# A change to a kernel

A Trainium2 kernel in raw Bass. Each change is traced through the code before it is run; then its result is given, and at the end why.

## The inputs

From the reference program:

~~~python
D_MODEL = 1024
BATCH = 1
SEQ = 512
DEPTH = 1
D_MIX = 2 * D_MODEL
D_ATT = D_MIX // 2
ATT_HEAD_DIM = 64
ATT_HEADS = D_ATT // ATT_HEAD_DIM
ATT_STEPS = 128
DILATIONS = (1, 4, 16)
D_SSM = D_MIX - D_ATT
SSM_HEAD_DIM = 64
SSM_HEADS = D_SSM // SSM_HEAD_DIM
SSM_GROUPS = 2
SSM_STATE = 128
CONV_WIDTH = 4
CHUNK = 128
D_CONV = D_SSM + 2 * SSM_GROUPS * SSM_STATE
D_IN_PROJ = 4 * D_ATT + D_SSM + D_CONV + SSM_HEADS
SPLITS = (D_ATT, 2 * D_ATT, 3 * D_ATT, 4 * D_ATT, 4 * D_ATT + D_SSM, 4 * D_ATT + D_SSM + D_CONV)
NORM_EPS = 1e-5
N_MIXERS = 2
EPS = 1e-6
GDN_QK_HEADS = 8
GDN_V_HEADS = 16
GDN_HEAD_DIM = 128
GDN_CONV = 4
GDN_CHUNK = 64
GDN_QK_W = GDN_QK_HEADS * GDN_HEAD_DIM
GDN_V_W = GDN_V_HEADS * GDN_HEAD_DIM
GDN_CONV_W = 2 * GDN_QK_W + GDN_V_W
GDN_IN = GDN_CONV_W + GDN_V_W + 2 * GDN_V_HEADS
NSA_HEADS = 16
NSA_GROUPS = 4
NSA_HPG = NSA_HEADS // NSA_GROUPS
NSA_HEAD_DIM = 64
NSA_CMP_LEN = 32
NSA_CMP_STRIDE = 16
NSA_SLC_LEN = 64
NSA_TOP_K = 8
def setup_inputs(seed=0):
    out = dict(first_inputs(seed))
    for name, value in second_inputs(seed + 1).items():
        if name != "x":
            out[name + "_2"] = value
    return out
def setup_inputs(seed=0):
    import zlib
    import numpy as np
    out = dict(_drawn_inputs(seed))
    spreads = {}
    factors = {'conv_b': 3.586, 'ada_b_2': 5.19, 'gdn_norm_w_2': 3.151}
    for name, (base, spread) in spreads.items():
        noise = np.random.default_rng([zlib.crc32(name.encode()), seed]).standard_normal(out[name].shape)
        drawn = base * np.exp(spread * noise) if base else spread * noise
        out[name] = jnp.asarray(drawn.astype(out[name].dtype))
    for name, factor in factors.items():
        out[name] = (out[name] * factor).astype(out[name].dtype)
    return out
~~~

## The kernel

This version passes the check below. Parts that the changes do not touch are left out, as marked.

~~~python
from contextlib import ExitStack
import numpy as np
import concourse.bass as bass
from concourse import mybir
F32 = mybir.dt.float32
F32R = mybir.dt.float32r
ALU = mybir.AluOpType
ACT = mybir.ActivationFunctionType
P = 128
SEQ, D_MODEL = 512, 1024
TT = SEQ // P
KT = D_MODEL // P
HALF = KT // 2
COLS = 512
# ... lines 15 to 73 left out
class Own:
# ... lines 75 to 80 left out
    def wait(self, n=None):
        self.eng.wait_ge(self.sem, self.base + (self.n if n is None else n))
def three_products(nc, out, w_hi, w_lo, x_hi, x_lo, first, last):
    nc.tensor.matmul(out, w_hi, x_hi, start=first, stop=False, skip_group_check=True)
    nc.tensor.matmul(out, w_hi, x_lo, start=False, stop=False, skip_group_check=True)
    return nc.tensor.matmul(out, w_lo, x_hi, start=False, stop=last, skip_group_check=True)
def build(nc, a):
    ctx = ExitStack()
    with ctx:
# ... lines 90 to 94 left out
        resid = sb("resid", [P, TT, D_MODEL])
        modc = sb("modc", [P, 3 * KT])
        row_f = sb("row_f", [P, TT])
# ... lines 98 to 182 left out
class WeightStream:
# ... lines 184 to 191 left out
    def load_ahead(sp, ahead, to, w, order=(0, 1)):
        for s in order:
            sp.dma_start(to[s], w[:, HALF * s:HALF * (s + 1), 0:COLS]).then_inc(ahead[s], 16)
# ... lines 195 to 210 left out
    def channels(self, pe, n, par, banks, x_hi, x_lo, banks_free):
        pe.wait_ge(banks_free, n + 1)
        for s in range(2):
            self.wait_unit(pe, s, n)
            for e in range(4):
                for kk in range(HALF):
                    k = HALF * s + kk
                    cols = slice(e * P, (e + 1) * P)
# ... lines 219 to 232 left out
class Halves:
    def __init__(self):
        self.parts = []
    def __getitem__(self, at):
        p, k, cols = at
        return self.parts[k // HALF][p, k % HALF, cols]
class StepSizes:
# ... lines 240 to 254 left out
    def exponentials(self, act):
        act.wait_ge(self.abs_ok, 1)
        self.nc.scalar.activation(self.soft[:, 2], self.soft[:, 1], ACT.Exp, scale=-1.0).then_inc(self.exp_ok, 1)
# ... lines 258 to 285 left out
def projections1(nc, a, ahead, split, raw, masks, small, cond, resid, qk, vals, tok, xbc, dt, adt, bias_in, pool_dmas):
# ... lines 287 to 292 left out
    with ctx:
# ... lines 294 to 306 left out
        ps = ctx.psum("ps1", [P, 8, COLS], F32)
# ... lines 308 to 330 left out
        def _(sp):
# ... lines 332 to 358 left out
            for h, to in enumerate(early_bias(resid)):
                sp.dma_start(to, a["att_bias"][h]).then_inc(bias_in[h], 16)
        @block.scalar
        def _(act):
            def high_x(i):
                ks = slice(KP * i, KP * (i + 1))
# ... lines 365 to 412 left out
            for j in range(B_Z):
# ... lines 414 to 417 left out
                read_out(N_Z + j, (N_Z + j) % 2, tok[:, :, j * COLS:(j + 1) * COLS], ACT.Silu)
# ... lines 419 to 429 left out
        def _(dve):
            nc.vector.memset(zeros, 0.0).then_inc(zeros_ok, 1)
            dve.sem_inc(w.lo_ready, 2)
            def low_x(i):
                ks = slice(KP * i, KP * (i + 1))
# ... lines 435 to 452 left out
            def modulate(m):
# ... lines 454 to 456 left out
                if k:
                    dve.wait_ge(mod_step, m - 1)
                    ins = nc.vector.scalar_tensor_tensor(out=acc, in0=rows, scalar=cond[:, k:k + 1], in1=acc,
                                                         op0=ALU.mult, op1=ALU.add)
# ... lines 461 to 481 left out
        def _(pe):
            pe.sem_inc(w.units_used, 2)
            pe.sem_inc(banks_free, 1)
            def steps_part(s):
                for k in range(HALF * s, HALF * (s + 1)):
                    if k % KP == 0:
                        pe.wait_ge(x_lo_ok, k // KP + 1)
                    mm = three_products(nc, ps[0:SSM_HEADS, 7, :], wdt_hi[:, k, :], wdt_lo[:, k, :], x_hi[:, k, :],
# ... lines 490 to 498 left out
            for part in (x_hi, x_lo):
                for e in range(4):
                    for kk in range(HALF):
                        nc.tensor.matmul(ps[:, e, :], w.hi[0][:, kk, e * P:(e + 1) * P], part[:, kk, :],
                                         start=part is x_hi and kk == 0, stop=False, skip_group_check=True)
            w.wait_unit(pe, 0, 0)
            for e in range(4):
                for kk in range(HALF):
# ... lines 507 to 511 left out
            for e in range(4):
                for kk in range(HALF):
                    k = HALF + kk
                    cols = slice(e * P, (e + 1) * P)
                    mm = three_products(nc, ps[:, e, :], w.hi[1][:, kk, cols], w.lo[1][:, kk, cols],
# ... lines 517 to 533 left out
def attention(nc, a, ahead, mix_in, raw, m_g, resid, masks, qk, vals, tok, bias_in):
    ctx = Phase(nc, "attention")
    with ctx:
        sb, sem = ctx.sb, ctx.sem
        ident = masks[:, IDENT, :]
        bias = early_bias(resid) + [resid[:, 0, SEQ * i:SEQ * (i + 1)] for i in range(2)]
# ... lines 540 to 584 left out
        def _(pe):
            def scores(p):
                for n, (x, qt) in enumerate(ORDER):
# ... lines 588 to 592 left out
                    rows = slice(64 * x, 64 * x + 64)
# ... lines 594 to 631 left out
        def _(dve):
            def add_bias(h, tiles):
# ... lines 634 to 637 left out
                for qt in tiles:
# ... lines 639 to 641 left out
                    nc.vector.tensor_tensor_reduce(
                        probs[:, h % 4, at:at + keys], score_bank(h % 2, qt), bias[h % 4][:, SEQ - keys:SEQ],
                        -QK_SCALE, 3e38, ALU.add, ALU.min, negmax[:, h % 4, qt:qt + 1]).then_inc(biased, 1)
# ... lines 645 to 650 left out
            def finish(h):
                x = h % 2
                dve.wait_ge(valued, h + 1)
                sums = ps_o[:, x, 0:65 * TT].rearrange("p (t c) -> p t c", c=65)
                nc.vector.reciprocal(recip[:, x, :], sums[:, :, HD]).then_inc(recip_ok, 1)
                dve.wait_ge(recip_ok, h + 1)
                for qt in range(TT):
                    y = tok[:, qt, h * HD:(h + 1) * HD]
                    nc.vector.scalar_tensor_tensor(out=y, in0=sums[:, qt, 0:HD], scalar=recip[:, x, qt:qt + 1], in1=y,
# ... lines 660 to 676 left out
        def _(act):
            def exponentials(h, tiles):
                for qt in tiles:
# ... lines 680 to 682 left out
                    nc.scalar.activation(probs[:, h % 4, at:at + keys], probs[:, h % 4, at:at + keys], ACT.Exp,
                                         scale=-1.0, bias=negmax[:, h % 4, qt:qt + 1]).then_inc(exped, 1)
# ... lines 685 to 705 left out
def scan_and_output(nc, a, ahead, wba, wba_in, mix_in, split, raw, att_f, m_g, masks, small, resid, row_f, tok, xbc, dt, adt, modc,
# ... lines 707 to 713 left out
    OUT_UNITS = ((0, 0), (0, 4), (1, 0), (1, 4), (0, 8), (0, 12), (1, 8), (1, 12))
# ... lines 715 to 717 left out
    with ctx:
# ... lines 719 to 721 left out
        m_hi = sb("m_hi", [P, KT, SEQ], F32R)
        m_lo = sb("m_lo", [P, KT, SEQ], F32R)
# ... lines 724 to 734 left out
        row_g = sb("row_g", [P, D_MODEL])
        row_b = sb("row_b", [P, D_MODEL])
        junk = sb("junk", [P, D_MODEL])
# ... lines 738 to 743 left out
        mod_acc = xbc[:].rearrange("p a b -> p (a b)")[:, 0:3 * D_MODEL]
        ps = ctx.psum("ps", [P, 8, COLS], F32)
# ... lines 746 to 757 left out
        acc_made, added = sem("acc_made"), sem("added")
        sum_ok = sem("sum_ok")
# ... lines 760 to 767 left out
        def heads_of(g):
            return slice(g * HPG, (g + 1) * HPG)
# ... lines 770 to 774 left out
        def _(sp):
            def load_unit(u):
                half, k = OUT_UNITS[u]
                sp.wait_ge(w.lo_ready, u - 1)
                sp.dma_start(raw[u % 2][:], w_v[:, k:k + HALF, half * COLS:(half + 1) * COLS]).then_inc(w.landed[u % 2], 16)
            sp.dma_start(resid[:], a["x"].rearrange("(t p) d -> p t d", p=P)).then_inc(rows_in, 16)
            sp.dma_start(row_g[:], a["ln_g"].partition_broadcast(P)).then_inc(rows_in, 16)
            sp.dma_start(row_b[:], a["ln_b"].partition_broadcast(P)).then_inc(rows_in, 16)
# ... lines 783 to 797 left out
        def _(pe):
            pe.sem_inc(w.units_used, 2)
            def turn(e):
                bank = 7 - e % 4 if e < KT else e % 4
                if e % KT >= 4:
                    pe.wait_ge(m_lo_ok, e - 3)
                for t in range(TT):
                    tr = nc.tensor.transpose(ps[:, bank, t * P:(t + 1) * P], tok[:, t, e * P:(e + 1) * P], ident)
# ... lines 806 to 847 left out
            def unit_tile(u, t, bank, first, last, lows=False):
                s, k0 = u % 2, OUT_UNITS[u][1]
                rows = slice(t * P, (t + 1) * P)
                for kk in range(HALF):
# ... lines 852 to 854 left out
                    mm = three_products(nc, ps[:, bank, :], m_hi[:, k, rows], m_lo[:, k, rows],
                                        w.hi[s][:, kk, :], w.lo[s][:, kk, :], first and kk == 0, last and kk == HALF - 1)
                return mm
            def group(i, parts=(0, 1)):
                n, t = divmod(i, TT)
                if i:
                    pe.wait_ge(added, i)
                for x in parts:
                    u = 2 * n + x
                    pe.wait_ge(w.lo_ready, u + 1)
                    if i == 0:
                        pe.wait_ge(m_lo_ok, KT if x else HALF + 1)
# ... lines 867 to 869 left out
                    elif x:
                        mm.then_inc(acc_made, 1)
            flat = adt[:].rearrange("p c h -> p (c h)")
            for n, mask in enumerate((upper, below, ones)):
# ... lines 874 to 893 left out
            for t in range(TT):
                if t == TT - 1:
                    pe.wait_ge(added, GROUPS)
# ... lines 897 to 903 left out
            for t in range(TT):
                mm = unit_tile(5, t, 4 + t, False, True)
                if t < TT - 1:
                    mm.then_inc(acc_made, 1)
# ... lines 908 to 912 left out
            for t in range(TT):
# ... lines 914 to 917 left out
                unit_tile(7, t, t, False, True).then_inc(acc_made, 1)
            pe.wait_ge(mod_in, 16)
            pe.wait_ge(added, GROUPS + 1)
# ... lines 921 to 924 left out
        def _(act):
            def round_unit(u):
                w.round(act, u % 2, u // 2)
            def high(e):
                act.wait_ge(turned, e + 1)
                bank = 7 - e % 4 if e < KT else e % 4
                nc.scalar.activation(m_hi[:, slot_of(e), :], ps[:, bank, :], ACT.Identity, scale=m_g[:, e:e + 1]).then_inc(m_hi_ok, 1)
# ... lines 932 to 946 left out
            def squares(c):
                act.wait_ge(z_ok, G * (c + 1))
                act.wait_ge(sum_ok, TT + c)
                nc.scalar.activation(junk[:], tok[:, c, D_MODEL:], ACT.Square, accum_out=sumsq[:, c:c + 1]).then_inc(sum_ok, 1)
# ... lines 951 to 962 left out
            for t in range(TT):
                if t:
                    act.wait_ge(sum_ok, t)
                nc.scalar.activation(junk[:], tok[:, t, 0:D_MODEL], ACT.Square, accum_out=att_f[:, t:t + 1]).then_inc(sum_ok, 1)
# ... lines 967 to 982 left out
            for t in range(TT):
# ... lines 984 to 988 left out
                act.wait_ge(sum_ok, 2 * TT + t)
                nc.scalar.activation(junk[:], resid[:, t, :], ACT.Square, accum_out=row_f[:, t:t + 1])\
                    .then_inc(sum_ok, 1)
                if t:
                    act.wait_ge(factor_ok, ROW_FACTOR[t - 1])
                    nc.scalar.activation(tok[:, t - 1, 0:D_MODEL], resid[:, t - 1, :], ACT.Copy, scale=row_f[:, t - 1:t])
        @block.gpsimd
        def _(pool):
            nc.gpsimd.memset(half_neg[:], -0.5).then_inc(pool_step, 1)
            steps = 1
            def rsqrt(values, of, scale, eps):
                nonlocal steps
                pool.wait_ge(pool_step, steps)
                nc.gpsimd.tensor_scalar(values, of, scale, eps, ALU.mult, ALU.add).then_inc(pool_step, 1)
# ... lines 1003 to 1020 left out
            for s in range(STEPS):
# ... lines 1022 to 1024 left out
                if s == 1:
                    pool.wait_ge(sum_ok, TT)
                    rsqrt(att_f[:], att_f[:], ALPHA ** 2 / D_MODEL, ALPHA ** 2 * EPS1)
            pool.wait_ge(sum_ok, 2 * TT)
            rsqrt(sumsq[:], sumsq[:], ALPHA ** 2 / D_MODEL, ALPHA ** 2 * EPS1)
# ... lines 1030 to 1032 left out
            def last_factor(t):
                pool.wait_ge(sum_ok, 2 * TT + t + 1)
                rsqrt(row_f[:, t:t + 1], row_f[:, t:t + 1], 1.0 / D_MODEL, EPS2)
# ... lines 1036 to 1041 left out
        def _(dve):
# ... lines 1043 to 1045 left out
            def low(e):
                dve.wait_ge(m_hi_ok, e + 1)
                bank = 7 - e % 4 if e < KT else e % 4
                nc.vector.scalar_tensor_tensor(out=m_lo[:, slot_of(e), :], in0=ps[:, bank, :], scalar=m_g[:, e:e + 1],
                                               in1=m_hi[:, slot_of(e), :], op0=ALU.mult, op1=ALU.subtract).then_inc(m_lo_ok, 1)
# ... lines 1051 to 1073 left out
            def outputs(s):
# ... lines 1075 to 1086 left out
                if c:
                    own.wait(y_step)
                    own.did(nc.vector.tensor_tensor(y[:], ps_yd, y[:], ALU.add))
                    y_step = own.n
                if s < FIRST:
                    dve.wait_ge(st_made, s + 1)
                    if c:
                        own.wait(state_step)
                        nc.vector.tensor_tensor(state[:, g], ps_st, state[:, g], ALU.add).then_inc(st_ok, 1)
# ... lines 1096 to 1100 left out
                own.did(nc.vector.tensor_tensor(y[:], y[:] if c else ps_yd, xs_tok[:, g], ALU.add))
                z = tok[:, c, D_MODEL + g * GW:D_MODEL + (g + 1) * GW].rearrange("p (h e) -> p h e", e=HD)
                own.wait()
                nc.vector.tensor_tensor(z, y[:], z, ALU.mult).then_inc(z_ok, 1)
            def add(half, t, bank, factor):
                x = resid[:, t, half * COLS:(half + 1) * COLS]
                nc.vector.scalar_tensor_tensor(out=x, in0=ps[:, bank, :], scalar=factor[:, t:t + 1], in1=x,
                                               op0=ALU.mult, op1=ALU.add).then_inc(added, 1)
            def add_group(i):
# ... lines 1110 to 1113 left out
                if t < TT - 1:
                    dve.wait_ge(acc_made, (TT - 1) * n + t + 1)
                else:
                    dve.wait_ge(w.units_used, 2 + 2 * (n + 1))
                add(n, t, ACC, att_f)
            def half_stats(half, t):
                own.did(nc.vector.bn_stats(stats[:, t, half, :], resid[:, t, half * COLS:(half + 1) * COLS]))
# ... lines 1121 to 1153 left out
            for t in range(TT):
                if t < TT - 1:
                    dve.wait_ge(acc_made, 2 * (TT - 1) + t + 1)
                else:
                    dve.wait_ge(w.units_used, 8)
                dve.wait_ge(added, t + 1)
                add(0, t, 4 + t, sumsq)
            rest(7)
            for t in range(TT):
                dve.wait_ge(added, GROUPS + t + 1)
                half_stats(0, t)
            def before_factor(t):
                dve.wait_ge(acc_made, 3 * (TT - 1) + t + 1)
                dve.wait_ge(added, TT + t + 1)
                add(1, t, t, sumsq)
                dve.wait_ge(added, GROUPS + TT + t + 1)
# ... lines 1170 to 1174 left out
                own.did(nc.vector.scalar_tensor_tensor(out=resid[:, t, :], in0=resid[:, t, :],
# ... lines 1176 to 1178 left out
            def after_factor(t, step):
                dve.wait_ge(factor_ok, LAYER_FACTOR[t])
                own.wait(step)
                nc.vector.scalar_tensor_tensor(out=resid[:, t, :], in0=resid[:, t, :], scalar=ln_f[:, t:t + 1],
                                               in1=row_b[:], op0=ALU.mult, op1=ALU.add).then_inc(normed, 1)
# ... lines 1184 to 1189 left out
            own.did(nc.vector.tensor_tensor(modc[:], ps[:, 4, 0:3 * KT], mod_b[:], ALU.add))
            own.wait()
            nc.vector.scalar_tensor_tensor(out=gain[:], in0=modc[:, KT:2 * KT], scalar=1.0, in1=g_col[:],
                                           op0=ALU.add, op1=ALU.mult)
def second_mixer(nc, a, ahead, wba, wba_in, split, raw, masks, resid, row_f, modc, gain, small, z):
# ... lines 1195 to 1197 left out
    B_CONV, B_Z, N_BA = D_CONV2 // COLS, D_Z2 // COLS, 2 * V_HEADS
    NB, HB = 2, 4
    ctx = Phase(nc, "mixer2")
    with ctx:
# ... lines 1202 to 1204 left out
        with ExitStack() as last:
            w3 = [last.enter_context(nc.sbuf_tensor(f"mixer2_w3_{n}", [P, HALF, COLS], F32R)) for n in ("hi", "lo")]
# ... lines 1207 to 1235 left out
        half = sb("half", [P, 2, HB * TT])
        sums = sb("sums", [P, 2, 2, TT])
        ms = sb("ms", [P, 2, TT])
        rs = sb("rs", [P, 2, 2, TT])
        pre, acc, soft, rows = spare_buffers(resid)
# ... lines 1241 to 1246 left out
        h_hi.parts.append(sb("ha_hi", [P, HALF, SEQ], F32R))
        h_lo.parts.append(sb("ha_lo", [P, HALF, SEQ], F32R))
        with ExitStack() as early:
            h_hi.parts.append(early.enter_context(nc.sbuf_tensor("mixer2_hb_hi", [P, HALF, SEQ], F32R)))
            h_lo.parts.append(early.enter_context(nc.sbuf_tensor("mixer2_hb_lo", [P, HALF, SEQ], F32R)))
# ... lines 1252 to 1256 left out
        S = sb("S", [P, 2, P])
        junk = sb("junk", [P, 2, P])
        xn = z[:, :, 0:D_MODEL]
# ... lines 1260 to 1262 left out
        C = resid[:].rearrange("p t (m c) -> p (t m) c", c=P)
# ... lines 1264 to 1270 left out
        Cf, Uf = space_t[:, 0], space_t[:, 1]
        steps, E = es[:, 0], es[:, 1]
        O = [flat(es[:, s]).rearrange("p (h c e) -> p h c e", h=2, c=TT) for s in range(2)]
        vr = [vr_all[:, s] for s in range(2)]
        vst = flat(raw[1][:])[:, 0:2 * SEQ].rearrange("p (h t) -> p h t", h=2)
        vr_first = flat(raw[1][:])[:, 2 * SEQ:].rearrange("p (h c e) -> p h c e", h=2, c=TT)
# ... lines 1277 to 1283 stand in the diff
        ps = ctx.psum("ps", [P, 8, COLS])
        Z_BANKS = (0, 1) * 4 + (6, 7, 2, 3, 4, 5, 0, 1)
        Y_BANKS = (1, 0, 6, 7, 2, 3, 1, 0)
        psA, psZ = ps[:, 2:4, :], ps[:, 4:6, :]
        psK, psO, psW = (ps[:, b, :].rearrange("p (n c) -> p n c", c=P) for b in (0, 6, 7))
        x1_out = sem("x1_out")
        xn_ok = sem("xn_ok")
# ... lines 1291 to 1308 left out
        pool_s = sem("pool_s")
# ... lines 1310 to 1345 left out
        wo_hi = sem("wo_hi")
        wo_lo = [sem(f"wo_lo{s}") for s in range(3)]
        yp_half, yp_made, yp_out = sem("yp_half"), sem("yp_made"), sem("yp_out")
        b_used = sem("b_used")
        acc_made = sem("acc_made")
        gate_in, gate_made, gate_out = sem("gate_in"), sem("gate_made"), sem("gate_out")
        part_ok = sem("part_ok")
# ... lines 1353 to 1358 stand in the diff
        OUT_LO = [w.lo[0], w.lo[1], w3[1]]
        block = ctx.enter_context(nc.Block())
        def out_count(v, place):
            return sum(OUT_UNITS[n][place] == OUT_UNITS[v][place] for n in range(v + 1))
        def out_rest(engine, queue, v):
            slot, r = OUT_UNITS[v][:2]
            queue.wait_ge(wo_hi, v + 1)
            engine.tensor_tensor(OUT_LO[slot][:], raw[r][:], OUT_HI[slot][:], ALU.subtract).then_inc(wo_lo[slot], 1)
# ... lines 1367 to 1378 left out
        UP, LOW = slice(0, 64), slice(64, P)
# ... lines 1380 to 1389 left out
        def _(sp):
            def load(n):
                for s in range(2):
                    w.load(sp, s, n, w_in[:, HALF * s:HALF * (s + 1), n * COLS:(n + 1) * COLS])
# ... lines 1394 to 1403 left out
            def load_out(v):
                _, r, k, half = OUT_UNITS[v]
                sp.dma_start(raw[r][:], w_out[:, k:k + HALF, half * COLS:(half + 1) * COLS]).then_inc(wo_in[r], 16)
            sp.dma_start(a["x1"].rearrange("(t p) d -> p t d", p=P), resid[:]).then_inc(x1_out, 16)
# ... lines 1408 to 1482 left out
            sp.wait_ge(ux_ok, 2 * NB * HB)
            sp.dma_start(row_g, a["final_g"].partition_broadcast(P)).then_inc(row_g_in, 16)
            sp.wait_ge(v_made, NB * HB * 4)
            sp.dma_start(resid[:], a["x1"].rearrange("(t p) d -> p t d", p=P)).then_inc(x_in, 16)
            out = a["out"].rearrange("(t p) d -> p t d", p=P)
            for t in range(TT - 1):
                sp.wait_ge(last_ok, t + 1)
                sp.dma_start(out[:, t, :], resid[:, t, :]).then_inc(out_s, 16)
            for n in range(2):
                cols = slice(n * COLS, (n + 1) * COLS)
                sp.wait_ge(last_ok, TT + n)
                sp.dma_start(out[:, TT - 1, cols], resid[:, TT - 1, cols]).then_inc(out_s, 16)
            sp.wait_ge(out_s, 16 * (TT + 1))
        @block.tensor
        def _(pe):
# ... lines 1498 to 1509 left out
            for s in range(2):
                w.wait_unit(pe, s, 0)
                for e in range(4):
                    for kk in range(HALF):
                        k = HALF * s + kk
                        cols = slice(e * P, (e + 1) * P)
# ... lines 1516 to 1519 left out
                        mm = three_products(nc, ps[:, e, :], w.hi[s][:, kk, cols], w.lo[s][:, kk, cols],
                                            h_hi[:, k, :], h_lo[:, k, :], k == 0, k == KT - 1)
                mm.then_inc(w.units_used, 1)
                if s == 0:
                    pe.wait_ge(low_ok, KT)
                    pe.wait_ge(ba_split, 2)
                    for k in range(KT):
                        mm = three_products(nc, ps[0:N_BA, 7, :], wba_hi[:, k, :], wba_lo[:, k, :], h_hi[:, k, :],
# ... lines 1528 to 1538 left out
            for n, mask in enumerate((upper, below, ones)):
                mm = nc.tensor.matmul(psA[:, 0, n * P:n * P + TT * V_HEADS], mask, flat(g[:]), start=True, stop=True)
            mm.then_inc(sums_ok, 1)
            def z_triple(u, half, kk):
                n, t = divmod(u, TT)
                rows_t = slice(t * P, (t + 1) * P)
# ... lines 1545 to 1557 left out
                k = HALF * half + kk
                mm = three_products(nc, ps[:, Z_BANKS[u], :], h_hi[:, k, rows_t], h_lo[:, k, rows_t],
                                    w.hi[half][:, kk, :], w.lo[half][:, kk, :], k == 0, k == KT - 1)
                if kk == HALF - 1:
# ... lines 1562 to 1565 left out
            def z_unit(v, half):
                for kk in range(HALF):
# ... lines 1568 to 1571 left out
            def build(i, j):
                slot = j % 2
                pe.wait_ge(st_in[slot], i * 128 + 32 * (j // 2 + 1))
# ... lines 1575 to 1582 left out
                for x, bank in enumerate((psO, psW)):
                    for c in range(TT):
                        tr = nc.tensor.transpose(bank[:, c, :], st[:, slot, x, c * P:(c + 1) * P], ident)
# ... lines 1586 to 1590 left out
                for c in range(TT):
                    cols = slice(c * P, (c + 1) * P)
                    for x in range(2):
                        mm = nc.tensor.matmul(psA[:, 1 - x, cols], st[:, slot, 1, cols], st[:, slot, x, cols],
# ... lines 1595 to 1617 left out
            def double(i, j, kind, lv, grp):
                bank = psZ if kind == "Z" else psA
# ... lines 1620 to 1636 left out
                for c in range(TT):
                    m = 4 * grp + c
                    out = bank[:, grp, c * P:(c + 1) * P]
# ... lines 1640 to 1650 left out
            def chunk_products(i, j, c, fill):
                slot, cols = j % 2, slice(c * P, (c + 1) * P)
                if c:
                    pe.wait_ge(s_ok, at(i, 5, j, S_COUNT[c]))
                    nc.tensor.matmul(flat(psK[:, 0:2, :]), st[:, slot, 1, cols], flat(S[:]), start=True, stop=True)\
                        .then_inc(ks_made, 1)
                    pe.wait_ge(o_ok, at(i, 4, j, c))
                    nc.tensor.matmul(flat(psO[:, 0:2, :]), st[:, slot, 0, cols], flat(S[:]), start=True, stop=True)\
                        .then_inc(qs_made, 1)
                else:
                    pe.wait_ge(st_in[slot], i * 128 + 32 * (j // 2 + 3))
# ... lines 1662 to 1669 left out
                for h in range(2):
                    rhs = R[:, h, :] if c else values_of(i, j)[:, h, 0, :]
                    mm = nc.tensor.matmul(psW[:, h, :], U[slot][:, 4 * h + c, :], rhs, start=True, stop=True)
# ... lines 1673 to 1688 left out
            def turn_m(e, bank):
                pe.wait_ge(z_ok, 8 * (e // 2 + 1))
                for t in range(TT):
                    tr = nc.tensor.transpose(ps[:, bank, t * P:(t + 1) * P], z[:, t, e * P:(e + 1) * P], ident)
                tr.then_inc(m_turned, 1)
            def y_triple(v, half, kk):
                n, t = divmod(v, TT)
                rows_t = slice(t * P, (t + 1) * P)
                k = HALF * half + kk
# ... lines 1698 to 1713 left out
                mm = three_products(nc, ps[:, Y_BANKS[v], :], m_hi[:, k, rows_t], m_lo[:, k, rows_t],
                                    w.hi[half][:, kk, :], w.lo[half][:, kk, :], k == 0, k == KT - 1)
                if kk == HALF - 1:
# ... lines 1717 to 1719 left out
                        mm.then_inc(yp_half, 1)
            def y_unit(v, half):
                for kk in range(HALF):
                    y_triple(v, half, kk)
            def y_pair(u, half):
                for v in (u, u + 1):
# ... lines 1726 to 1737 stand in the diff
                pe.wait_ge(gate_in, 1)
                nc.tensor.matmul(ps[:, 1, :], ones, diag[:, b * COLS:(b + 1) * COLS], start=True, stop=True)\
                    .then_inc(gate_made, 1)
            FIRST = [(8, 0), (9, 0), (10, 0), (8, 1), (9, 1), (11, 0), (10, 1), (11, 1)] +\
                    [(8 + n % HALF, n // HALF) for n in range(2 * HALF, TT * HALF)]
            def last_fill(n):
# ... lines 1744 to 1750 left out
                if n >= 5:
                    k, t = FIRST[n - 5]
                    pe.wait_ge(m_lo_ok, 9 + max(k - 8, t))
                    out_triple(0, k, t)
# ... lines 1755 to 1770 left out
            for i in range(NB):
# ... lines 1772 to 1822 left out
            for k, t in FIRST[11:]:
                mm = out_triple(0, k, t)
# ... lines 1825 to 1827 left out
            for t in range(TT):
                for k in (12, 13):
                    out_triple(0, k, t)
            for e in (14, 15):
                turn_m(e, 15 - e)
            pe.wait_ge(heads_out, NB)
            pe.wait_ge(wo_lo[0], 4)
            for t in range(TT):
                if t == 2:
                    pe.wait_ge(m_lo_ok, 16)
                for k in range(8, 12):
                    out_triple(1, k, t)
            for t in range(TT):
                for k in (14, 15):
# ... lines 1842 to 1850 stand in the diff
            act.dma_start(masks2[:], a["masks2"]).then_inc(consts_in, 16)
            act.sem_inc(w.hi_ready, 1)
            for e in range(KT):
                act.wait_ge(h_turned, e + 1)
                nc.scalar.activation(h_hi[:, e, :], ps[:, 4 + e % 4, :], ACT.Identity, scale=gain[:, e:e + 1],
                                     bias=modc[:, e:e + 1]).then_inc(high_ok, 1)
            w.round(act, 1, 0)
            act.wait_ge(wba_in, 16)
# ... lines 1859 to 1870 left out
            nc.scalar.activation(beta[:], ba[:, :, 0:V_HEADS], ACT.Exp, scale=-1.0).then_inc(beta_step, 1)
# ... lines 1872 to 1874 left out
            def evacuate_z(u):
                n, t = divmod(u, TT)
                act.wait_ge(zp_made, u + 1)
                nc.scalar.activation(z[:, t, n * COLS:(n + 1) * COLS], ps[:, Z_BANKS[u], :], ACT.Silu).then_inc(zp_out, 1)
# ... lines 1879 to 1903 left out
            def squares(i, j):
# ... lines 1905 to 1907 left out
                for bank, to in ((psO, ssq), (psW, ssk)):
                    for c in range(TT):
                        nc.scalar.activation(bank[:, c, :], bank[:, c, :], ACT.Square, accum_out=to[:, j, c:c + 1])\
# ... lines 1911 to 1917 left out
            def compact(i, j):
                act.wait_ge(c_ok, at(i, 1, j, 1))
                for r in range(4):
                    rows_r = slice(32 * r, 32 * r + 32)
                    nc.scalar.activation(Cc[rows_r, 8 * j:8 * j + 8, :], C[rows_r, 8 * j:8 * j + 8, rows_r], ACT.Copy)\
                        .then_inc(cc_ok, 1)
            def evacuate(i, j, kind, lv, grp):
                q = 2 * lv + grp + 1
                ms4 = slice(4 * grp, 4 * grp + 4)
# ... lines 1927 to 1940 left out
            def out_squares(i, j, c):
# ... lines 1942 to 1944 left out
                for h in range(2):
                    nc.scalar.activation(junk[:, h, :], O[j % 2][:, h, c, :], ACT.Square, scale=P ** -0.5,
                                         accum_out=sums[:, j % 2, h, c:c + 1]).then_inc(osq_ok, 1)
            def high(e, bank):
                act.wait_ge(m_turned, e + 1)
                nc.scalar.activation(m_hi[:, e % 8, :], ps[:, bank, :], ACT.Identity, scale=m_g[:, e:e + 1])\
                    .then_inc(m_hi_ok, 1)
            def round_out(v, done, count):
                slot, r = OUT_UNITS[v][:2]
                act.wait_ge(wo_in[r], 16 * out_count(v, 1))
                act.wait_ge(done, count)
                nc.scalar.activation(OUT_HI[slot][:], raw[r][:], ACT.Copy).then_inc(wo_hi, 1)
            def evacuate_y(u):
                n, t = divmod(u, TT)
                act.wait_ge(yp_made, u + 1)
                nc.scalar.activation(partial[:, t, n * COLS:(n + 1) * COLS], ps[:, Y_BANKS[u], :], ACT.Copy).then_inc(yp_out, 1)
            def gate_out_half(b):
                act.wait_ge(gate_made, b + 1)
                nc.scalar.activation(row_b[:, b * COLS:(b + 1) * COLS], ps[:, 1, :], ACT.Copy).then_inc(gate_out, 1)
            def chunk_part(i, j, c, fill):
                if c:
                    act.wait_ge(qs_made, at(i, 3, j, c))
                    act.wait_ge(o_ok, at(i, 4, j, c))
                    for h in range(2):
                        nc.scalar.activation(qt[:, h, :], psO[:, h, :], ACT.Copy,
                                             scale=dsel[:, 0, 2 * j + h, c:c + 1]).then_inc(qt_ok, 1)
# ... lines 1971 to 2009 left out
            for i in range(NB):
# ... lines 2011 to 2066 left out
                out_squares(i, HB - 1, TT - 1)
            act.wait_ge(heads_out, NB)
            for e in (12, 13):
                high(e, 13 - e)
            round_out(6, b_used, 1)
            round_out(7, o_made, NB * HB * TT)
            for e in (14, 15):
# ... lines 2074 to 2086 stand in the diff
                nc.gpsimd.memset(half[:, n, :], e).then_inc(pool_s, 1)
            pool.wait_ge(pool_s, 2)
            def log_decay_steps(i, j):
                if j:
                    pool.wait_ge(seg_made, at(i, 1, j - 1, 1))
                gs = gsel[:, 2 * j:2 * j + 2, :].rearrange("p h c -> p (h c)")
                nc.gpsimd.tensor_tensor(steps, upper.unsqueeze(1).broadcast_to([P, 8, P]),
                                        gs.unsqueeze(2).broadcast_to([P, 8, P]), ALU.mult).then_inc(steps_ok, 1)
            def expand(i, j, compact, full, done):
                for grp in range(2):
                    if done is tx_ok:
                        pool.wait_ge(v_made, at(i, 4, j - 1, 2 + grp + 1))
                    expand_group(nc.gpsimd, j, grp, compact, full, done)
            def norm_factor(i, j):
                pool.wait_ge(osq_ok, at(i, 8, j, 8))
                nc.gpsimd.tensor_tensor(ms[:], sums[:, j % 2], qe[:, j, :].unsqueeze(1).broadcast_to([P, 2, TT]),
                                        ALU.add).then_inc(pool_s, 1)
                pool.wait_ge(pool_s, at(i, 1, j, 3))
# ... lines 2105 to 2118 left out
            def add_partial(t):
                if t:
                    pool.wait_ge(part_ok, 2 * t)
                nc.gpsimd.tensor_tensor(gated, partial[:, t, :], row_b, ALU.mult).then_inc(part_ok, 1)
                pool.wait_ge(part_ok, 2 * t + 1)
                nc.gpsimd.tensor_tensor(resid[:, t, :], resid[:, t, :], gated, ALU.add).then_inc(part_ok, 1)
# ... lines 2125 to 2134 left out
            for i in range(NB):
# ... lines 2136 to 2160 left out
                else:
# ... lines 2162 to 2164 left out
                    pool.wait_ge(z_ok, 8 * (NB * HB - 1))
                    for t in range(3):
                        add_partial(t)
                gate_heads(i, HB - 1)
                norm_factor(i, HB - 1)
                finish(i, HB - 1)
            add_partial(3)
            out_rest(nc.gpsimd, pool, 7)
            for t in range(TT):
# ... lines 2174 to 2185 stand in the diff
            own = Own(dve, own_s)
            dve.sem_inc(w.lo_ready, 2)
            nc.vector.tensor_scalar(xn[:, TT - 1, :], resid[:, TT - 1, :], row_f[:, TT - 1:TT], None, ALU.mult).then_inc(xn_ok, 1)
            w.rest(nc.vector, dve, 0, 0)
            for e in range(KT):
                dve.wait_ge(high_ok, e + 1)
                nc.vector.scalar_tensor_tensor(out=h[:, e, :], in0=ps[:, 4 + e % 4, :], scalar=gain[:, e:e + 1],
                                               in1=h_hi[:, e, :], op0=ALU.mult, op1=ALU.subtract).then_inc(h_ok, 1)
                dve.wait_ge(h_ok, e + 1)
                nc.vector.tensor_scalar(h_lo[:, e, :], h[:, e, :], modc[:, e:e + 1], None, ALU.add).then_inc(low_ok, 1)
# ... lines 2196 to 2209 left out
            def select(i):
# ... lines 2211 to 2215 left out
                heads = slice(i * (2 * HB), (i + 1) * (2 * HB))
# ... lines 2217 to 2219 left out
            for b in range(B_CONV):
# ... lines 2221 to 2225 left out
                if b == 1:
                    soft_steps.finish(dve).then_inc(g_ok, 1)
                    dve.wait_ge(beta_step, 1)
                    nc.vector.tensor_scalar(beta[:], beta[:], 1.0, None, ALU.add).then_inc(beta_step, 1)
# ... lines 2230 to 2232 left out
            def select_decays(i):
# ... lines 2234 to 2236 left out
                heads = slice(i * (2 * HB), (i + 1) * (2 * HB))
# ... lines 2238 to 2240 left out
            def scale_kq(i, j):
                dve.wait_ge(sq_ok, at(i, 8, j, 8))
                nc.vector.tensor_scalar(kss[:, j, :], ssk[:, j, :], EPS2, None, ALU.add).then_inc(kss_ok, 1)
# ... lines 2244 to 2270 left out
            def factors(i):
                nc.vector.tensor_scalar(qe[:], ssq[:], EPS2, P * EPS2, ALU.add, ALU.mult).then_inc(scales_ok, 1)
# ... lines 2273 to 2277 left out
            def invert_32(i, beside):
# ... lines 2279 to 2283 left out
                for s in range(31):
                    if s in beside:
                        beside[s]()
                    later, rows_s = slice(s + 1, 32), s + 1
# ... lines 2288 to 2293 left out
                    own.did(nc.vector.tensor_tensor(ud[:, later, 0:rows_s], ud[:, later, 0:rows_s], t, ALU.add))
# ... lines 2295 to 2316 left out
            def chunk_part(i, j, c, fill):
                slot = j % 2
# ... lines 2319 to 2336 left out
                if c < TT - 1:
# ... lines 2338 to 2340 left out
                    if c:
                        dve.wait_ge(s_ok, at(i, 5, j, S_COUNT[c]))
                        for h in range(2):
                            nc.vector.scalar_tensor_tensor(out=S[:, h, :], in0=S[:, h, :],
                                                           scalar=dsel[:, 2, 2 * j + h, c:c + 1], in1=psK[:, 2 + h, :],
                                                           op0=ALU.mult, op1=ALU.add).then_inc(s_ok, 1)
# ... lines 2347 to 2350 left out
                out = O[slot][:, :, c, :]
                if c == 0 and j >= 2:
                    dve.wait_ge(z_gated, at(i, 1, j - 2, 1))
                if c:
                    dve.wait_ge(qt_ok, at(i, 6, j, 2 * c))
                    nc.vector.tensor_tensor(out, psO[:, 2:4, :], qt[:], ALU.add).then_inc(o_ok, 1)
# ... lines 2357 to 2359 left out
            def low(e, bank):
                dve.wait_ge(m_hi_ok, e + 1)
                nc.vector.scalar_tensor_tensor(out=m_lo[:, e % 8, :], in0=ps[:, bank, :], scalar=m_g[:, e:e + 1],
                                               in1=m_hi[:, e % 8, :], op0=ALU.mult, op1=ALU.subtract).then_inc(m_lo_ok, 1)
# ... lines 2364 to 2406 left out
            for i in range(NB):
# ... lines 2408 to 2411 left out
            def finish_row(t, halves=1):
# ... lines 2413 to 2415 left out
                for n in range(halves):
                    cols = slice(n * D_MODEL // halves, (n + 1) * D_MODEL // halves)
                    nc.vector.scalar_tensor_tensor(out=resid[:, t, cols], in0=resid[:, t, cols], scalar=row_f[:, t:t + 1],
                                                   in1=row_g[:, cols], op0=ALU.mult, op1=ALU.mult).then_inc(last_ok, 1)
            def add_gated(x, y, gate, n):
                own.did(nc.vector.tensor_tensor(scratch[1][:, 0:n], y, gate, ALU.mult))
                own.wait()
# ... lines 2423 to 2429 stand in the diff
                    if half_n == 0:
                        dve.wait_ge(part_ok, 2 * (t + 1))
                    add_gated(resid[:, t, cols], ps[:, (2, 3, 4, 5, 6, 7, 0, 1)[TT * half_n + t], :], row_b[:, cols], COLS)\
# ... lines 2433 to 2438 stand in the diff
    import numpy as _np
    import concourse.bacc as _bacc
    from concourse.bass_utils import run_bass_kernel_spmd as _run
    nc = _bacc.Bacc("TRN2", target_bir_lowering=False, num_devices=1)
    f = {k: _np.ascontiguousarray(v) for k, v in inputs.items()}
    def by_channel(v):
        return _np.ascontiguousarray(v.reshape(-1, P).T)
# ... lines 2446 to 2472 left out
    a["x1"] = nc.dram_tensor("x1_kept", (SEQ, D_MODEL), F32, kind="Internal").ap()
    a["mod"] = nc.dram_tensor("mod_kept", (P, 2, MOD_COLS), F32, kind="Internal").ap()
    a["qkv"] = nc.dram_tensor("qkv_kept", (D_CONV2 // P, P, SEQ), F32, kind="Internal").ap()
    a["out"] = nc.dram_tensor("out_0", (1, SEQ, D_MODEL), F32, kind="ExternalOutput").ap()[0]
# ... lines 2477 to 2479 left out
~~~

## The check

Each version is built for the chip and then run in the instruction-level simulator with its race detector on. The run must end, and the outputs must be finite and agree with the reference within bounds. A version can fail by a data race, a semaphore race, a deadlock, NaN or inf, wrong values, a read of memory that it has not written, or a refusal by the build. The simulator fills memory that was never written with NaN and refuses most reads of bytes that still belong to an earlier tile.

## Change 1, to the kernel above

~~~diff
--- before.py
+++ after.py
@@ -1277,7 +1277,7 @@
         m_hi, m_lo = h_hi, h_lo
         partial = z[:, :, 0:D_MODEL]
         gated = flat(es[:, 0])
-        halves = sums[:, :, 0, :]
+        halves, last_sum = sums[:, :, 0, :], sums[:, 0, 1, TT - 1:TT]
         row_g, row_b = flat(Uc[:]), flat(Tc[:])
         diag = space_t[:, 0, 0:D_MODEL]
         scratch = [flat(ktok[:].rearrange("p j c e -> p (j c) e"))[:, D_MODEL * n:D_MODEL * (n + 1)] for n in range(2)]
@@ -1353,6 +1353,7 @@
         added, sum_ok, factor_ok, last_ok = sem("added"), sem("sum_ok"), sem("factor_ok"), sem("last_ok")
         out_s = sem("out_s")
         S_COUNT = (0, 1, 3, 5)
+        QUARTERS = (slice(0, COLS // 2), slice(COLS // 2, COLS))
         OUT_UNITS = ((0, 0, 0, 0), (1, 0, 4, 0), (0, 0, 0, 1), (1, 1, 4, 1),
                      (0, 0, 8, 0), (1, 0, 12, 0), (0, 0, 8, 1), (2, 1, 12, 1))
         OUT_HI = [w.hi[0], w.hi[1], w3[0]]
@@ -1726,12 +1727,12 @@
                     y_unit(v, half)
             def out_bank(half, t):
                 return (2, 3, 4, 5, 6, 7, 0, 1)[TT * half + t]
-            def out_triple(half, k, t):
+            def out_triple(half, k, t, cols=slice(0, COLS)):
                 v = 4 + 2 * half + (k - 8) // HALF
                 slot = OUT_UNITS[v][0]
                 rows_t = slice(t * P, (t + 1) * P)
-                return three_products(nc, ps[:, out_bank(half, t), :], m_hi[:, k - 8, rows_t], m_lo[:, k - 8, rows_t],
-                                      OUT_HI[slot][:, k % HALF, :], OUT_LO[slot][:, k % HALF, :], k == 8, k == 15)
+                return three_products(nc, ps[:, out_bank(half, t), cols], m_hi[:, k - 8, rows_t], m_lo[:, k - 8, rows_t],
+                                      OUT_HI[slot][:, k % HALF, cols], OUT_LO[slot][:, k % HALF, cols], k == 8, k == 15)
             def gate_row(b):
                 if b:
                     pe.wait_ge(gate_out, b)
@@ -1842,9 +1843,13 @@
                     mm = out_triple(0, k, t)
                 mm.then_inc(acc_made, 1)
             pe.wait_ge(wo_lo[2], 1)
-            for t in range(TT):
+            for t in range(TT - 1):
                 for k in range(12, 16):
                     mm = out_triple(1, k, t)
+                mm.then_inc(acc_made, 1)
+            for cols in QUARTERS:
+                for k in range(12, 16):
+                    mm = out_triple(1, k, TT - 1, cols)
                 mm.then_inc(acc_made, 1)
         @block.scalar
         def _(act):
@@ -2074,13 +2079,19 @@
                 high(e, 15 - e)
             for half_n in range(2):
                 cols = slice(half_n * COLS, (half_n + 1) * COLS)
-                for t in range(TT):
+                for t in range(TT - half_n):
                     n = TT * half_n + t
                     act.wait_ge(added, n + 1)
                     if n:
                         act.wait_ge(sum_ok, n)
                     nc.scalar.activation(scratch[0][:, cols], resid[:, t, cols], ACT.Square, scale=D_MODEL ** -0.5,
                                          accum_out=halves[:, half_n, t:t + 1]).then_inc(sum_ok, 1)
+            for n, quarter in enumerate(QUARTERS):
+                cols = slice(COLS + quarter.start, COLS + quarter.stop)
+                act.wait_ge(added, 2 * TT + n)
+                act.wait_ge(sum_ok, 2 * TT - 1 + n)
+                nc.scalar.activation(scratch[0][:, cols], resid[:, TT - 1, cols], ACT.Square, scale=D_MODEL ** -0.5,
+                                     accum_out=(halves[:, 1, TT - 1:TT], last_sum)[n]).then_inc(sum_ok, 1)
         @block.gpsimd
         def _(pool):
             for n, e in enumerate((0.5, -0.5)):
@@ -2174,12 +2185,17 @@
                 pool.wait_ge(sum_ok, t + 1)
                 nc.gpsimd.tensor_scalar(halves[:, 0, t:t + 1], halves[:, 0, t:t + 1], 1.0, EPS2, ALU.mult, ALU.add)\
                     .then_inc(pool_s, 1)
+            pool.wait_ge(pool_s, 2 + NB * HB + TT)
             for t in range(TT):
                 pool.wait_ge(sum_ok, TT + t + 1)
-                pool.wait_ge(pool_s, 2 + NB * HB + TT)
-                nc.gpsimd.tensor_tensor(row_f[:, t:t + 1], halves[:, 0, t:t + 1], halves[:, 1, t:t + 1], ALU.add)\
-                    .then_inc(pool_s, 1)
-                pool.wait_ge(pool_s, 2 + NB * HB + TT + t + 1)
+                if t == TT - 1:
+                    nc.gpsimd.tensor_tensor(halves[:, 0, t:t + 1], halves[:, 0, t:t + 1], halves[:, 1, t:t + 1], ALU.add)\
+                        .then_inc(pool_s, 1)
+                    pool.wait_ge(pool_s, 2 + NB * HB + TT + t + 1)
+                    pool.wait_ge(sum_ok, 2 * TT + 1)
+                other = last_sum if t == TT - 1 else halves[:, 1, t:t + 1]
+                nc.gpsimd.tensor_tensor(row_f[:, t:t + 1], halves[:, 0, t:t + 1], other, ALU.add).then_inc(pool_s, 1)
+                pool.wait_ge(pool_s, 2 + NB * HB + TT + t + 1 + t // (TT - 1))
                 nc.gpsimd.tensor_tensor(row_f[:, t:t + 1], row_f[:, t:t + 1], half[:, 1, 0:1], ALU.pow).then_inc(factor_ok, 1)
         @block.vector
         def _(dve):
@@ -2423,7 +2439,7 @@
                 return nc.vector.tensor_tensor(x, x, scratch[1][:, 0:n], ALU.add)
             for half_n in range(2):
                 cols = slice(half_n * COLS, (half_n + 1) * COLS)
-                for t in range(TT):
+                for t in range(TT - half_n):
                     dve.wait_ge(acc_made, TT * half_n + t + 1)
                     if half_n or t:
                         dve.wait_ge(added, TT * half_n + t)
@@ -2433,6 +2449,11 @@
                         .then_inc(added, 1)
                     if half_n and t in (1, 2):
                         finish_row(t - 1)
+            for n, quarter in enumerate(QUARTERS):
+                cols = slice(COLS + quarter.start, COLS + quarter.stop)
+                dve.wait_ge(acc_made, 2 * TT + n)
+                dve.wait_ge(added, 2 * TT - 1 + n)
+                add_gated(resid[:, TT - 1, cols], ps[:, 1, quarter], row_b[:, cols], COLS // 2).then_inc(added, 1)
             finish_row(2)
             finish_row(3, 2)
 def kernel(**inputs):
~~~

### Trace

1. The diff, hunk by hunk.
 - `last_sum = sums[:, 0, 1, TT - 1:TT]`: a [128,1] view of SBUF `sums`.
 - `QUARTERS`: columns 0:256 and 256:512.
 - `out_triple` gains `cols`, slicing the PSUM output and the moving operand.
 - PE tail: tiles 0 to 2 as before; tile 3 of half 1 in two column pieces, each with an `acc_made` increment.
 - ACT tail: half 1 has three squares, then two quarter squares; touches `added`, `sum_ok`, `halves`, `last_sum`, `scratch[0]`.
 - Pool tail: one hoisted wait and one extra add for row 3; touches `pool_s`, `sum_ok`, `row_f`.
 - DVE tail: half 1 has three tiles, then two quarters; touches `acc_made`, `added`, `scratch[1]`, one PSUM bank.

2. `acc_made` counts. Half 0 gives 1 to 4. Half 1 tiles 0, 1, 2 give 5, 6, 7; the quarters give 8 and 9. DVE waits `TT * half_n + t + 1`: 5, 6, 7 for half 1, then `2 * TT + n`, which is 8 and 9. Each wait matches the increment of its own piece. The Trainium skill's TensorE page says matmuls start and complete in program order, so the increment on the k=15 third product covers the whole piece.

3. Accumulation flags. Tile 3 of half 1 was opened at full width for k 8 to 11 by `out_triple(1, k, t)`. That call uses the default 0:512, so `first` at k=8 cleared the bits of the bank and set them on all 512 columns. The new calls have k 12 to 15, so start is False. Each quarter adds onto set bits, and the second quarter clears nothing of the first. Stop at k=15 comes once per quarter; the PSUM page says it has no effect on hardware. Output and moving operand are both 256 wide, and the stationary [128,128] is unchanged. Values are right.

4. `added` and `sum_ok`. DVE raises `added` to 4 in half 0 and to 7 after three tiles. Quarter 0 waits 7 and makes 8; quarter 1 waits 8 and makes 9. ACT quarter n waits `added` 8 and 9. On `sum_ok`, ACT has 4 after half 0 and 7 after half 1; the quarters wait 7 and 8 and make 8 and 9. ACT reads `resid[:, 3, 512:768]` after 8, and DVE is then writing 768:1024, which is disjoint. The counts close.

5. Pool counts. The base is `2 + NB * HB + TT` = 2 + 8 + 4 = 14. Rows 0, 1, 2 raise it to 15, 16, 17, and each waits `14 + t + 1`. For row 3 the first add makes 18, and the wait is 14 + 3 + 1 = 18. Then `sum_ok` 9 is awaited, the second add makes 19, and the last wait is 14 + 3 + 1 + 1 = 19. The in-place `halves[:, 0, 3:4]` write is finished before it is read. Before that, `sum_ok` 8 covers `halves[:, 1, 3:4]`. `factor_ok` still ends at 4. No hang here.

6. Is `last_sum` free when ACT writes it? `halves` is `sums[:, :, 0, :]`, so index 1 in the third dimension does not alias it. Its bytes were last read by `norm_factor` for an even j (`sums[:, j % 2]`). Pool issues `add_partial(3)` after the last `norm_factor`, which waits its own `pool_s` result. DVE waits `part_ok` 8 at half 0, row 3, before `added` reaches 9. The read precedes the write through that chain. The first read under the new name follows `sum_ok` 9. All operands are SBUF, legal for GpSimd.

7. `scratch[1]` on DVE. `add_gated` writes it, `own.wait()` holds the second operation until it lands, and the next `added` wait holds the next overwrite until that second operation has read it. For quarter 0 that is `added` 7, for quarter 1 `added` 8. ACT's `scratch[0]` is the other half of the buffer, and its quarter writes follow earlier `sum_ok` waits. Closed.

8. Which PSUM bank do the two quarters use? `out_bank(1, 3)` is entry 4 + 3 = 7 of `(2, 3, 4, 5, 6, 7, 0, 1)`, so bank 1. A bank is 512 fp32, so both quarters, 0:256 and 256:512, lie in bank 1 on all 128 partitions. PE's tail is:
 `for cols in QUARTERS:` ... `mm = out_triple(1, k, TT - 1, cols)` ... `mm.then_inc(acc_made, 1)`.
 After quarter 0, `acc_made` is 8 and PE goes straight on with 12 matmuls into `ps[:, 1, 256:512]`. No wait stands between the pieces.

9. What does DVE do at 8? `dve.wait_ge(acc_made, 2 * TT + n)` with n=0 passes, `added` 7 passes, and `add_gated(resid[:, TT - 1, cols], ps[:, 1, quarter], ...)` reads `ps[:, 1, 0:256]`. That is a VectorE read of bank 1 in all four quadrants while TensorE writes bank 1 in the same quadrants. The bytes differ, but the bank does not. The PSUM page says to guard by bank × quadrant and not by address, and that a TensorE write with a VectorE access at disjoint columns of one bank still collides, with wrong data for the reader.

10. Can anything else order them? DVE could be late: after tile 2 it runs `finish_row(1)`, which depends on ACT and Pool. That is timing, not a semaphore. No wait by DVE before quarter 0 needs `acc_made` 9, and no wait by PE before quarter 1 needs `added` 8. Before the change the only read of bank 1 in this tail followed the single increment after its last matmul, so the access was ordered. Tiles 0 to 2 use banks 6, 7, 0, each finished before its increment.

11. The quarter 1 read waits 9, after PE's last matmul, so that one is safe. `finish_row(2)` and `finish_row(3, 2)` keep their counts, with `last_ok` still reaching 5.

12. Forecast. All counts, flags and new operands hold. The one fault is in steps 8 and 9: PE writing columns 256:512 of bank 1 while DVE reads columns 0:256, with nothing between them. It is a bank conflict on the ordering graph whatever the timing, though actual overlap depends on how late DVE is. A detector that compares bytes only, or only overlap in time, could let it through. A PSUM bank conflict is the expected first failure.

Verdict before the run: it fails with a data race (chance of passing: 23 in 100).

### Result

The version failed with a data race.

~~~text
PsumBankConflict: PSUM bank conflict (core 0): DVE READ(mixer2_ps) and the earlier PE WRITE(mixer2_ps) both use PSUM bank 1, partitions 0-31, and nothing orders them: the earlier instruction is PE instruction #4682 and engine DVE is only synchronized with PE instructions through #4670.
Prior Instruction I-7488 :  PE Matmult out=[dt.float32@mixer2_ps_set+768:[[4096, 128], [1, 256]]] in=[dt.float32r@mixer2_w3_hi_set+1792:[[2048, 128], [1, 256]], dt.float32r@mixer2_hb_lo_set+1920:[[2048, 128], [1, 128]]] start_tensor_calc=False stop_tensor_calc=True tile_size=(128, 128) tile_position=(0, 0)  update:S[mixer2_acc_made]++1
Current Instruction I-10060 : DVE TensorTensor wait:S[mixer2_added]>=7 out=[dt.float32@mixer2_ktok_set+1024:[[2048, 128], [1, 256]]] in=[dt.float32@mixer2_ps_set+512:[[4096, 128], [1, 256]], dt.float32@mixer2_Tc_set+512:[[1024, 128], [1, 256]]] op=AluOpType.mult  update:S[mixer2_own_s]++1
~~~

## Trying a fix

Steps 8 to 10 already found it: DVE's TensorTensor reads `mixer2_ps` bank 1, columns 0:256, knowing PE only through #4670, while #4682 is quarter 1's last product into columns 256:512. The repair gives quarter 1 its own bank 2, once `added` 1 frees it.

~~~diff
--- before.py
+++ after.py
@@ -1728,9 +1728,10 @@
             def out_bank(half, t):
                 return (2, 3, 4, 5, 6, 7, 0, 1)[TT * half + t]
-            def out_triple(half, k, t, cols=slice(0, COLS)):
+            def out_triple(half, k, t, cols=slice(0, COLS), bank=None):
                 v = 4 + 2 * half + (k - 8) // HALF
                 slot = OUT_UNITS[v][0]
                 rows_t = slice(t * P, (t + 1) * P)
-                return three_products(nc, ps[:, out_bank(half, t), cols], m_hi[:, k - 8, rows_t], m_lo[:, k - 8, rows_t],
+                bank = out_bank(half, t) if bank is None else bank
+                return three_products(nc, ps[:, bank, cols], m_hi[:, k - 8, rows_t], m_lo[:, k - 8, rows_t],
                                       OUT_HI[slot][:, k % HALF, cols], OUT_LO[slot][:, k % HALF, cols], k == 8, k == 15)
             def gate_row(b):
@@ -1838,5 +1839,5 @@
                     pe.wait_ge(m_lo_ok, 16)
                 for k in range(8, 12):
-                    out_triple(1, k, t)
+                    out_triple(1, k, t, QUARTERS[0] if t == TT - 1 else slice(0, COLS))
             for t in range(TT):
                 for k in (14, 15):
@@ -1848,7 +1849,9 @@
                     mm = out_triple(1, k, t)
                 mm.then_inc(acc_made, 1)
-            for cols in QUARTERS:
-                for k in range(12, 16):
-                    mm = out_triple(1, k, TT - 1, cols)
+            for n, cols in enumerate(QUARTERS):
+                if n:
+                    pe.wait_ge(added, 1)
+                for k in range(8 if n else 12, 16):
+                    mm = out_triple(1, k, TT - 1, cols, 1 + n)
                 mm.then_inc(acc_made, 1)
         @block.scalar
@@ -2454,5 +2457,5 @@
                 dve.wait_ge(acc_made, 2 * TT + n)
                 dve.wait_ge(added, 2 * TT - 1 + n)
-                add_gated(resid[:, TT - 1, cols], ps[:, 1, quarter], row_b[:, cols], COLS // 2).then_inc(added, 1)
+                add_gated(resid[:, TT - 1, cols], ps[:, 1 + n, quarter], row_b[:, cols], COLS // 2).then_inc(added, 1)
             finish_row(2)
             finish_row(3, 2)
~~~

Quarter 0 stays in bank 1, whose last write precedes `acc_made` 8. Quarter 1 runs k 8 to 15 in bank 2, opened by its own start flag after DVE's half 0 read. Unit 6 is the last in slot 0, so its weights should remain. `added` 1 needs only earlier PE and Pool work, so no cycle arises, and all counts stay. The residual risk is a left-out reuse of those weights or a second fault behind the first. Chance of passing: 88 in 100.

The patched version passed the check.

The run confirms the patched order in the simulator; it was not run on a chip. The patch cures the fault. It gives up early accumulation of quarter 1's k 8 to 11, whose 12 matmuls now follow `wo_lo[2]`. The forecast's "needs only earlier PE and Pool work" is too narrow: DVE raises `added`, and ACT writes `row_b`. That slot 0's weights survive was a guess over left-out lines; the pass supports it.

## Why change 1 failed

The rule that decides the case is the one step 9 takes from the PSUM page: order is needed per bank and quadrant, not per byte. Before the change one increment followed all of this tile's matmuls, which ordered the read.

A chip is exposed too: the page reports `PSUM_COLLISION` and mostly wrong data for colliding reads, also at disjoint columns. Whether the two overlap in time on a chip is not run.

The trace in hindsight. Steps 8 and 9 decided it, and they hold. Step 10 rightly set timing aside, because no semaphore orders the two.

The result settles the doubt in step 12: for two engines in PSUM the detector works by bank, quadrant and ordering, not by bytes. The patched version keeps the `sum_ok`, `pool_s` and `last_sum` code of steps 4 to 6 unchanged, so those closures held in the simulator.

To carry over. When one PSUM tile's accumulation is split into column pieces that are released separately, check whether the pieces share a bank: a reader released by the first piece can collide with TensorE's writes of the next, though the columns are disjoint, unless a wait orders the two.
